# A change to a kernel

A Trainium2 kernel in Tile. Each change is traced through the code before it is run; then its result is given, and at the end why.

## The reference

~~~python
import math
import jax, jax.numpy as jnp
from jax import lax
import numpy as np
D_MODEL = 2048
BATCH = 1
SEQ = 512
DEPTH = 1
CHUNK = 64
Q_BLOCK = 128
HEAD_DIM = 128
D_MIX = D_MODEL
D_SB = D_MIX // 2
D_CH = D_MIX - D_SB
N_HEADS_SB = D_SB // HEAD_DIM
N_HEADS_CH = D_CH // HEAD_DIM
LEFT_CHUNKS = 8
BAND = LEFT_CHUNKS + 1
REL_CLIP = 256
N_REL = REL_CLIP + CHUNK
D_IN = 4 * D_SB + 4 * D_CH
NORM_EPS = 1e-6
NEG_BIG = -1e30
kernel_name = "hybrid_stickbreak_chunkband_trunk"
def rms_norm(x, g):
    xf = x.astype(jnp.float32)
    y = xf * lax.rsqrt(jnp.mean(xf * xf, axis=-1, keepdims=True) + NORM_EPS)
    return (y * g.astype(jnp.float32)).astype(x.dtype)
def split_heads(t, n_heads):
    b, s, _ = t.shape
    return t.reshape(b, s, n_heads, HEAD_DIM).transpose(0, 2, 1, 3)
def merge_heads(t):
    b, h, s, d = t.shape
    return t.transpose(0, 2, 1, 3).reshape(b, s, h * d)
def stick_breaking_attention(q, k, v):
    seq = q.shape[2]
    scale = q.shape[-1] ** -0.5
    outs = []
    for blk in range(seq // Q_BLOCK):
        t0 = blk * Q_BLOCK
        t1 = t0 + Q_BLOCK
        qb = q[:, :, t0:t1]
        kb = k[:, :, :t1]
        vb = v[:, :, :t1]
        z = jnp.einsum('bhtd,bhsd->bhts', qb, kb).astype(jnp.float32) * scale
        t_idx = jnp.arange(t0, t1)[:, None]
        s_idx = jnp.arange(t1)[None, :]
        causal = s_idx < t_idx
        log_stay = jnp.where(causal, jax.nn.log_sigmoid(-z), 0.0)
        after = lax.cumsum(log_stay, axis=3, reverse=True) - log_stay
        w = jnp.where(causal, jnp.exp(jax.nn.log_sigmoid(z) + after), 0.0)
        outs.append(jnp.einsum('bhts,bhsd->bhtd', w.astype(v.dtype), vb))
    return jnp.concatenate(outs, axis=2)
def chunk_band_attention(q, k, v, q_gain, k_gain, rel_table):
    b, h, seq, d = q.shape
    nc = seq // CHUNK
    q = rms_norm(q, q_gain)
    k = rms_norm(k, k_gain)
    qc = q.reshape(b, h, nc, CHUNK, d)
    pad = ((0, 0), (0, 0), (LEFT_CHUNKS * CHUNK, 0), (0, 0))
    kc = jnp.pad(k, pad).reshape(b, h, nc + LEFT_CHUNKS, CHUNK, d)
    vc = jnp.pad(v, pad).reshape(b, h, nc + LEFT_CHUNKS, CHUNK, d)
    band_idx = jnp.arange(nc)[:, None] + jnp.arange(BAND)[None, :]
    kband = kc[:, :, band_idx].reshape(b, h, nc, BAND * CHUNK, d)
    vband = vc[:, :, band_idx].reshape(b, h, nc, BAND * CHUNK, d)
    scores = jnp.einsum('bhcid,bhcpd->bhcip', qc, kband).astype(jnp.float32) * (d ** -0.5)
    i_pos = np.arange(CHUNK)[:, None]
    p_pos = np.arange(BAND * CHUNK)[None, :]
    dist = LEFT_CHUNKS * CHUNK + i_pos - p_pos
    rel_idx = np.clip(dist, -(CHUNK - 1), REL_CLIP) + (CHUNK - 1)
    bias = rel_table.astype(jnp.float32)[:, rel_idx]
    scores = scores + bias[None, :, None]
    valid = jnp.repeat(band_idx >= LEFT_CHUNKS, CHUNK, axis=1)
    scores = jnp.where(valid[None, None, :, None, :], scores, NEG_BIG)
    probs = jax.nn.softmax(scores, axis=-1)
    out = jnp.einsum('bhcip,bhcpd->bhcid', probs.astype(v.dtype), vband)
    return out.reshape(b, h, seq, d)
def setup_inputs(seed: int = 0) -> dict:
    key = jax.random.key(seed)
    ks = jax.random.split(key, 8)
    x = jax.random.normal(ks[0], (BATCH, SEQ, D_MODEL), jnp.float32)
    norm_g = 1.0 + 0.02 * jax.random.normal(ks[1], (DEPTH, D_MODEL), jnp.float32)
    w_in = jax.random.normal(ks[2], (DEPTH, D_MODEL, D_IN), jnp.float32) * D_MODEL ** -0.5
    q_norm_g = 1.0 + 0.02 * jax.random.normal(ks[3], (DEPTH, HEAD_DIM), jnp.float32)
    k_norm_g = 1.0 + 0.02 * jax.random.normal(ks[4], (DEPTH, HEAD_DIM), jnp.float32)
    rel_bias = 0.1 * jax.random.normal(ks[5], (DEPTH, N_HEADS_CH, N_REL), jnp.float32)
    w_out = jax.random.normal(ks[6], (DEPTH, D_MIX, D_MODEL), jnp.float32) * D_MIX ** -0.5
    return {"x": x, "norm_g": norm_g, "w_in": w_in, "q_norm_g": q_norm_g,
            "k_norm_g": k_norm_g, "rel_bias": rel_bias, "w_out": w_out}
def reference(x, norm_g, w_in, q_norm_g, k_norm_g, rel_bias, w_out):
    splits = np.cumsum([D_SB, D_SB, D_SB, D_SB, D_CH, D_CH, D_CH])
    for layer in range(DEPTH):
        h = rms_norm(x, norm_g[layer])
        proj = jnp.einsum('bsd,de->bse', h, w_in[layer])
        qa, ka, va, ga, qb, kb, vb, gb = jnp.split(proj, splits, axis=-1)
        ya = stick_breaking_attention(split_heads(qa, N_HEADS_SB),
                                      split_heads(ka, N_HEADS_SB),
                                      split_heads(va, N_HEADS_SB))
        yb = chunk_band_attention(split_heads(qb, N_HEADS_CH),
                                  split_heads(kb, N_HEADS_CH),
                                  split_heads(vb, N_HEADS_CH),
                                  q_norm_g[layer], k_norm_g[layer], rel_bias[layer])
        mixed = jnp.concatenate([merge_heads(ya) * jax.nn.silu(ga),
                                 merge_heads(yb) * jax.nn.silu(gb)], axis=-1)
        x = x + jnp.einsum('bse,ed->bsd', mixed, w_out[layer])
    return x
_drawn_inputs = setup_inputs
def setup_inputs(seed=0):
    import zlib
    import numpy as np
    out = dict(_drawn_inputs(seed))
    spreads = {}
    factors = {'norm_g': 6.422, 'q_norm_g': 8.0, 'k_norm_g': 8.0, 'rel_bias': 8.0}
    for name, (base, spread) in spreads.items():
        noise = np.random.default_rng([zlib.crc32(name.encode()), seed]).standard_normal(out[name].shape)
        drawn = base * np.exp(spread * noise) if base else spread * noise
        out[name] = __import__('jax').numpy.asarray(drawn.astype(out[name].dtype))
    for name, factor in factors.items():
        out[name] = (out[name] * factor).astype(out[name].dtype)
    return out
~~~

## The kernel

This version passes the check below. Parts that the changes do not touch are left out, as marked.

~~~python
import heapq
from contextlib import ExitStack
import concourse.bass as bass
import concourse.tile as tile
from concourse import mybir
from concourse._compat import with_exitstack
F32 = mybir.dt.float32
F32R = mybir.dt.float32r
BF16 = mybir.dt.bfloat16
AF = mybir.ActivationFunctionType
ALU = mybir.AluOpType
PSUM = bass.MemoryType.PSUM
P = 128
S = 512
D = 2048
NT = S // P
NK = D // P
HD = 128
NH = 8
NG = 8
REL_CLIP = 256
CHUNK = 64
EPS = 1e-6
NEG_BIG = -1e30
SCALE = HD ** -0.5
TABLES = "natural_log_exp_and_others"
H = 256
NP = 7
NU = 4 * NG
NR = 4
NJ = 8
WINOGRAD = (("A11", "B11", 0), ("A12", "B21", 1), ("s3", "T3", 2), ("A22", "T4", 7), ("s1", "T1", 3),
            ("s4", "B22", 6), ("s2", "T2", 4))
LAST = tuple(WINOGRAD[i] for i in (0, 1, 2, 6, 4, 5, 3))
FIRST = tuple(WINOGRAD[i] for i in (0, 1, 6, 2, 4, 3, 5))
PLAIN = (("A11", "B11", 1), ("A11", "B12", 6), ("A21", "B11", 7), ("A21", "B12", 5),
         ("A12", "B21", 1), ("A12", "B22", 6), ("A22", "B21", 7), ("A22", "B22", 5))
ALONE = {1: 0, 6: 1, 7: 2, 5: 3}
BOTH = (("A11", "B1", 1), ("A21", "B1", 7), ("A12", "B2", 1), ("A22", "B2", 7))
COVERS = dict(B1=("B11", "B12"), B2=("B21", "B22"))
TWO = {1: (1, 6), 7: (7, 5)}
TOKENS = dict(B11=0, B21=1, B22=2, T1=3, T3=4, T2=5, T4=6)
SLOT = dict(A11=0, A21=1, s3=1, A12=4, A22=5, s1=8, s2=9, s4=12)
PLAIN_STEPS = 8
SPARE = (5, 6, 7)
WARM = 8
@with_exitstack
def trunk_kernel(ctx: ExitStack, tc: tile.TileContext, xT, xn, wi, wqk, wo, ng, qg, kg, rel, out):
    nc = tc.nc
    cp = ctx.enter_context(tc.tile_pool(name="cp", bufs=1))
    wp = ctx.enter_context(tc.tile_pool(name="wp", bufs=1))
    ps = ctx.enter_context(tc.tile_pool(name="ps", bufs=1, space=PSUM))
    dp = ctx.enter_context(tc.tile_pool(name="dp", bufs=1, space=bass.MemoryType.DRAM))
    ctx.enter_context(tc.manual_schedule())
    act, dve, pe, sp, pool = nc.scalar, nc.vector, nc.tensor, nc.sync, nc.gpsimd
    def single(shape, name, dt=F32):
        return cp.tile(shape, dt, tag=name, name=name)
    def tmp(shape, tag, name, dt=F32, bufs=1):
        return wp.tile(shape, dt, tag=tag, name=name, bufs=bufs)
# ... lines 60 to 70 left out
    R = single([P, S], "R")
    banks = ps.tile([P, 8, S], F32, tag="banks", name="banks")
    halves = banks.rearrange("p a (b c) -> p (a b) c", c=H)
    mixd = [dp.tile([P, S], F32, tag=f"mixd{i}", name=f"mixd{i}") for i in range(2 * NG)]
    sp.dma_start(ng_t, ng)
    clock = [0.0]
    events, ready, waiting = [], dict(PE=[], DVE=[], ACT=[], POOL=[], SP=[]), []
    busy = dict.fromkeys(ready, 0.0)
    held = dict.fromkeys(ready, 0.0)
# ... lines 80 to 82 left out
    def later(t, fn):
        count[0] += 1
        heapq.heappush(events, (t, count[0], fn))
    class Op:
        def __init__(self, engine, cost, fn, due=None, lag=0.0, quick=False):
            self.engine, self.cost, self.fn, self.lag, self.quick = engine, cost, fn, lag, quick
            self.due = due if callable(due) else (lambda d=clock[0] + LATE if due is None else due: d)
            self.hold = False
    LATE = 5.0
    RATE, LANDING = 290e3, 2.4
    def DV(w, fn, due=None, n=1):
        return Op("DVE", (0.075 + 1.04e-3 * w) * n, fn, due)
    def AC(w, fn, due=None, n=1):
        return Op("ACT", (0.085 + 0.85e-3 * w) * n, fn, due)
    def STT(w, fn, due=None):
        return Op("DVE", 0.13 + 1.04e-3 * w, fn, due)
    def M(cost, fn):
        return Op("PE", cost, fn, 0.0)
    def G(cost, fn, due=None):
        return Op("POOL", cost, fn, due)
    def L_(nbytes, fn, due=None):
        return Op("SP", 0.47, fn, due, lag=nbytes)
    def advance(gen, rank):
        r = next(gen, None)
        if r is None:
            return
        if isinstance(r, Op):
            wait = 0.06 if r.engine != "PE" else 1.4 if position[0] < at_step[step_of[NU - 4, 0]] else 0.4
            later(clock[0] + wait, lambda: ready[r.engine].append((r, gen, rank, count[0])))
        else:
            waiting.append((rank, r, gen))
    def spawn(gen, rank=(0,)):
        advance(gen, rank)
    def issue(engine, op):
        op.fn()
        busy[engine] = clock[0] + op.cost
        if op.lag:
            dma_free[0] = max(dma_free[0], clock[0] + op.cost) + op.lag / RATE
            return busy[engine] if op.quick else dma_free[0] + LANDING
        return busy[engine] + (0.17 if engine == "PE" else 0.1)
    def schedule(next_product):
        while True:
            while True:
                go_on = False
                for w in sorted(waiting, key=lambda w: w[0]):
                    if w in waiting and w[1]():
                        waiting.remove(w)
                        advance(w[2], w[0])
                        go_on = True
                if not go_on:
                    break
            for e in ready:
                if busy[e] > clock[0] + 1e-9:
                    continue
                if ready[e]:
                    k = min(ready[e], key=lambda k: (k[0].due(), k[3]))
                    if clock[0] < held[e] - 1e-9 and k[0].due() > clock[0] + 1.5:
                        continue
                    ready[e].remove(k)
# ... lines 142 to 145 left out
                    if op.hold:
                        held[e] = busy[e] + 0.2
                        later(held[e], lambda: None)
                elif e == "PE":
                    op = next_product()
                    if op is not None:
                        later(issue(e, op), op.after)
                        later(busy[e], lambda: None)
            if not events:
                break
            clock[0] = events[0][0]
            while events and events[0][0] <= clock[0] + 1e-9:
                heapq.heappop(events)[2]()
    sequence = list(range(NU))
    sequence[-5:] = [NU - 4, NU - 3, NU - 5, NU - 2, NU - 1]
    steps_ = [(u, r) for u in sequence[2:] for r in range(NR)]
    steps_ = [(u, r) for r in range(NR) for u in range(2)] + steps_
    steps_ += [(NU + q, j) for q in range(4) for j in range(NJ)]
    NS = len(steps_)
    def chunk(u):
        g, kind = u // 4, u % 4
        return (16 if g % 2 else 0) + kind * 4 + g // 2
    def rows(n):
        u, r = steps_[n]
        if u < NU:
            return (wi[chunk(u), h + r // 2, :, r % 2 * 2:r % 2 * 2 + 2, :] for h in (0, 2))
        q, i, h = u - NU, r // 2, r % 2
        return (wo[2 * i + k, q, :, h, :].rearrange("p (a b) -> p a b", b=H) for k in (1, 0))
    program = []
    at_step = {}
    def put(n, a, names):
        at_step.setdefault(n, len(program))
        program.extend((n, x, a) for x in names)
    def plain(u, r):
        return u < 2 or u == NU and r < PLAIN_STEPS
    def alone(u):
        return plain(u, (NR if u < NU else NJ) - 1)
    for n, (u, r) in enumerate(steps_):
        names = (BOTH if u < NU else PLAIN) if plain(u, r) else LAST if r == (NR if u < NU else NJ) - 1 else FIRST if u > NU and r == 0 else WINOGRAD
        if n == 0:
            for kk in range(2):
                put(n, 0, [x + ((kk,),) for x in names])
        elif u < NU:
            put(n, 0, names)
        elif u == NU + 3 and r > NJ - 3:
            if r == NJ - 1:
                for a in range(2):
                    for x in LAST:
                        for n_ in (n - 1, n):
                            put(n_, a, (x,))
        elif r in (0, NJ - 1):
            for a in range(2):
                put(n, a, names)
        else:
            for x in names:
                for a in range(2):
                    put(n, a, (x,))
    at_part, last_use, last_half = {}, {}, {}
    def filled(x):
        return TWO[x[2]] if x[1] in COVERS else (x[2],)
    for k, (n, x, a) in enumerate(program):
        at_part.setdefault((n, SLOT[x[0]] // 8), k)
        last_use[n, SLOT[x[0]] // 8] = k
        for y in filled(x):
            last_half[steps_[n][0], a, y] = k
    having = [[n for n in range(NS) if (n, p_) in at_part] for p_ in range(2)]
    step_of = {s_: n for n, s_ in enumerate(steps_)}
    blocks = [1 if steps_[n][0] >= NU or len(x) > 3 else 2 for n, x, a in program]
    takes = [(0.71 if x[1] in COVERS else 0.37) * b_ for (n, x, a), b_ in zip(program, blocks)]
    begins = [0.0]
    for t_ in takes:
        begins.append(begins[-1] + t_)
    position = [0]
    def need(k, before=0.0):
        return lambda: clock[0] + begins[k] - begins[position[0]] - before
    wt_, whl = {}, {}
    def load(n, i, kk=None):
        if n not in wt_:
            wt_[n] = tmp([P, 14 * P], "wt", f"wt{n}", bufs=3)
        x = slice(0, 2) if kk is None else slice(kk, kk + 1)
        sp.dma_start(wt_[n][:, 2 * i * H:2 * (i + 1) * H].rearrange("p (a b) -> p a b", b=H)[:, x, :], list(rows(n))[i][:, x, :])
        if i and kk != 0:
            done.add(("loading", n))
    def some(x, first, *steps):
        v = x[:, first * P:(first + 1) * P]
        return bass.AP(tensor=v.tensor, offset=v.offset, ap=[v.ap[0]] + [[d * P, 2] for d in steps] + [[1, P]])
    def step_weights(n):
        yield lambda: n == 0 or ("loading", n - 1) in done
        yield lambda: n < 3 or ("split", n - 3, 0) in done and (("split", n - 3, 1) in done or (n - 3, 1) not in at_part)
        k = at_part[n, 0]
        if n < 2:
            for kk in range(2) if n == 0 else (None,):
                for i in range(2):
                    k_ = k + 2 * i + 4 * (kk or 0)
                    yield Op("SP", 0.47, lambda: load(n, i, kk), need(k_, 8), lag=P * (2048 if kk is None else 1024), quick=True)
                    spawn(landed_half(n, k_, i, kk), (0, n, i))
            return
        def both():
            for i in range(2):
                load(n, i)
        yield Op("SP", 0.94, both, need(k, 7), lag=P * 4096)
        if plain(*steps_[n]):
            yield from split(n, 0, k)
        else:
            yield from sums(n, k, at_part[n, 1])
    def landed_half(n, k, i, kk):
        at_ = dma_free[0] + LANDING
        later(at_, lambda: None)
        yield lambda: clock[0] >= at_ - 1e-9
        yield from split(n, 0, k, i, kk)
    def sums(n, k0, k1):
        t = wt_[n]
        yield DV(512, lambda: dve.tensor_tensor(out=some(t, 8, -7, 2), in0=some(t, 5, -5, 2), in1=some(t, 1, 0, 2), op=ALU.add),
                need(k0, 4))
        spawn(split(n, 0, k0), (0, n))
        yield DV(256, lambda: dve.tensor_tensor(out=some(t, 9, 2), in0=some(t, 8, 2), in1=some(t, 0, 2), op=ALU.add), need(k1, 4))
        yield DV(256, lambda: dve.tensor_tensor(out=some(t, 12, 1), in0=some(t, 9, 2), in1=some(t, 4, 2), op=ALU.add), need(k1, 3.5))
        yield from split(n, 1, k1)
    def split(n, part, k, piece=None, kk=None):
        w = (8 * P, 6 * P)[part]
        c = slice(0, w) if piece is None else slice(piece * w // 2, (piece + 1) * w // 2)
        if kk is not None:
            c = slice(c.start + kk * H, c.start + (kk + 1) * H)
        t = wt_[n][:, part * 8 * P + c.start:part * 8 * P + c.stop]
        i = having[part].index(n)
        yield lambda: ((i < 1 or ("hi", having[part][i - 1], part) in done)
                       and (i < 2 or position[0] > last_use[having[part][i - 2], part]))
        def hi():
            if (n, part) not in whl:
                whl[n, part] = [tmp([P, w], f"{x_}{part}", f"{x_}{part}_{n}", F32R, bufs=2) for x_ in ("wh", "wl")]
                done.add(("hi", n, part))
            act.copy(whl[n, part][0][:, c], t)
        yield AC(c.stop - c.start, hi, need(k, 2.6))
        h, l = whl[n, part]
        yield DV(c.stop - c.start, lambda: dve.tensor_tensor(out=l[:, c], in0=t, in1=h[:, c].bitcast(F32), op=ALU.subtract),
                 need(k, 0.5))
        for x in (2,) if part else (0, 1) if piece is None else (piece,):
            done.add(("w", n, x) if kk is None else ("w", n, x, kk))
        if part or all(("w", n, x) in done or all(("w", n, x, y) in done for y in range(2)) for x in range(2)):
            done.add(("split", n, part))
    def weights(n, name, kk=None):
        a, d = SLOT[name], 1 if name == "s4" else 2
        x = whl[n, a // 8]
        a %= 8
        if kk is None:
            return [some(v, a, d) for v in x]
        a = (a + kk * d) * P
        return [v[:, a:a + P] for v in x]
    XH, XL = {}, {}
    XB, xb_tiles = {}, {}
    STAGE = "cq", "ck", "cv", "cg"
    def xb(j):
        tag, i = ("v", j - 6) if j > 5 else (("wth", "wtl")[j // 3], j % 3)
        if tag not in xb_tiles:
            shape = dict(v=[P, 2, S]).get(tag, [P, 13, P])
            xb_tiles[tag] = tmp(shape, tag, f"xb{tag}", F32R)
        t = xb_tiles[tag].rearrange("p a b -> p (a b)")[:, i * S:(i + 1) * S]
        XB[j] = [t[:, :H], t[:, H:]]
        return XB[j]
    def activations(j, mixed):
        if mixed:
            g = j // 2 * 2
            yield lambda: (("store", g, j % 2) in done and ("store", g + 1, j % 2) in done
                           and position[0] > at_step[step_of[NU - 1, j // 2]] + 6)
            yield lambda: all(emptied(t_, NG - 1) for t_ in STAGE[:2]) if j % 2 == 0 else ("scores", 2 * NG - 1) in done
            k = at_step[step_of[NU, j]]
            kt, dt = at_step[step_of[NU + plain(NU, j), j]], 0
        else:
            k = at_step[step_of[0, j // 2]] + (len(BOTH) if j == 1 else 0)
            kt, dt = (at_step[step_of[0, j // 2 + 2]], 8) if j < 4 else (at_step[step_of[2, j // 2]], 0)
        lot = ("stage", j % 2 if mixed else j % 4)
        yield lambda: lot not in done
        done.add(lot)
        if mixed and j % 2:
            rt = tmp([P, 2, 4 * H], "qk", f"x{j}{mixed}")
            r, t = rt[:, 0, :], rt[:, 1, :]
        elif mixed:
            r, t = (tmp([P, 4 * H], t_, f"x{t_}{j}{mixed}") for t_ in STAGE[:2])
        else:
            r, t = tmp([P, 4 * H], STAGE[j % 4], f"x{j}"), None
        h = XH[j] = wp.tile([P, 7, H], F32R, tag=f"xh{j}", name=f"xh{j}", bufs=1)
        l = XL[j] = wp.tile([P, 7, H], F32R, tag=f"xl{j}", name=f"xl{j}", bufs=1)
        f = lambda x: x.rearrange("p a b -> p (a b)")
        a, b = (mixd[NJ + j], mixd[j]) if mixed else (xT[:, j, :], xT[:, j + NJ, :])
        queue, engine = (act, "ACT") if j == 0 and not mixed else (sp, "SP")
        first = lambda: queue.dma_start(r.rearrange("p (a b) -> p a b", b=H)[:, 0:4:3, :], a.rearrange("p (a b) -> p a b", b=H))
        second = lambda: queue.dma_start(r[:, H:3 * H], b)
        one = ("B11",), f(h[:, :1]), f(l[:, :1])
        spawn(raw(j, mixed, Op(engine, 0.47, first, need(k, 10), lag=P * 2048), r, k,
                  [(0, 1) + one] + ([(3, 4, ("B12",)) + ((f(h[:, 6:]), f(l[:, 6:])) if not mixed else (None, None))] if not mixed or plain(NU, j) else []), j, not mixed), (0, 0, j))
        spawn(raw(j, mixed, Op(engine, 0.47, second, need(k, 9), lag=P * 2048), r, k + (4 if mixed else 2),
                  [(1, 3, ("B21", "B22"), f(h[:, 1:3]), f(l[:, 1:3]))], j + NJ, not mixed), (0, 0, j))
        yield lambda: all(("scaled", j, i, mixed) in done for i in (j, j + NJ))
        if mixed:
            two = lambda x: x.rearrange("p (a b) -> p a b", b=H)
            yield DV(512, lambda: dve.tensor_tensor(out=two(t[:, :2 * H]), in0=r[:, None, 3 * H:].to_broadcast([P, 2, H]),
                                                   in1=two(r)[:, 0:3:2, :], op=ALU.subtract), need(kt, dt + 4))
            yield DV(256, lambda: dve.tensor_tensor(out=t[:, 2 * H:3 * H], in0=t[:, :H], in1=r[:, 2 * H:3 * H], op=ALU.subtract), need(kt, dt + 4))
            yield DV(256, lambda: dve.tensor_tensor(out=t[:, 3 * H:], in0=t[:, 2 * H:3 * H], in1=r[:, H:2 * H], op=ALU.add), need(kt, dt + 4))
        else:
# ... lines 346 to 348 left out
            shape = [P, 2, S] if tag == "v" else [P, 13, P]
            t = tmp(shape, tag, f"xt{j}").rearrange("p a b -> p (a b)")[:, :4 * H]
            q = lambda x, i: x[:, i * H:(i + 1) * H]
            g1, g2 = ng_t[:, j:j + 1], ng_t[:, j + NJ:j + NJ + 1]
# ... lines 353 to 356 left out
        if not mixed:
            spawn(released(j, lot), (0, 0, j))
            yield lambda: position[0] >= at_step[step_of[1, j // 2]] + len(BOTH)
        yield AC(1024, lambda: act.copy(f(h[:, 3:]), t), need(kt, dt + 2.6))
        yield DV(1024, lambda: dve.tensor_tensor(out=f(l[:, 3:]), in0=t, in1=f(h[:, 3:]).bitcast(F32), op=ALU.subtract), need(kt, dt + 0.5))
        done.update(("x", j, x, mixed) for x in ("T1", "T2", "T3", "T4"))
        if not mixed:
            done.remove(("sums", tag))
        names = ("B11", "B21") + (("B12",) if not mixed or plain(NU, j) else ())
        yield lambda: all(("x", j, x, mixed) in done for x in names)
        if mixed:
            done.remove(lot)
        done.add(("staged", j, mixed))
    def released(j, lot):
        yield lambda: all(("x", j, x, 0) in done for x in ("B11", "B12", "B21"))
        done.remove(lot)
        done.add(("released", j))
    def raw(j, mixed, load_, r, k, parts, channels, scaled):
        yield load_
        for x in parts:
            g_ = None
            if scaled:
                g_ = ng_t[:, channels:channels + 1]
                if x[2] == ("B12",):
                    s_ = r[:, 3 * H:]
                    if j:
                        yield AC(H, lambda: act.activation(s_, s_, AF.Copy, scale=g_), need(k, 3.5))
                    else:
                        yield DV(H, lambda: dve.tensor_scalar(out=s_, in0=s_, scalar1=g_, scalar2=None, op0=ALU.mult), need(k, 3.5))
                    done.add(("scaled", j, channels, mixed))
                    g_ = None
            spawn(raw_split(j, mixed, r, k, g_, *x), (0, 0, j))
        done.add(("scaled", j, channels, mixed))
    def raw_split(j, mixed, r, k, gain, x0, x1, names, h, l):
        if h is None:
            yield lambda: ("values", 2 * NG - 1) in done
            h, l = xb(j)
        s_ = r[:, x0 * H:x1 * H]
        if gain is None:
            yield AC((x1 - x0) * H, lambda: act.copy(h, s_), need(k, 2.6))
            yield DV((x1 - x0) * H, lambda: dve.tensor_tensor(out=l, in0=s_, in1=h.bitcast(F32), op=ALU.subtract), need(k, 0.5))
        else:
            yield AC((x1 - x0) * H, lambda: act.activation(h, s_, AF.Copy, scale=gain), need(k, 2.6))
            yield STT((x1 - x0) * H, lambda: dve.scalar_tensor_tensor(out=l, in0=s_, scalar=gain, in1=h.bitcast(F32), op0=ALU.mult,
                                                                    op1=ALU.subtract), need(k, 0.5))
        done.update(("x", j, x, mixed) for x in names)
    def three(o, lh, ll, rh, rl, start, stop, **kw):
        pe.matmul(o, lh, rh, start=start, stop=False, **kw)
        pe.matmul(o, lh, rl, start=False, stop=False, **kw)
        pe.matmul(o, ll, rh, start=False, stop=stop, **kw)
    def unit_banks(u, a):
        if alone(u):
            return ((0, 1), (2, 3))[u] if u < NU else ((4, 0), (1, 3))[a]
        if a:
            return 3, 5, 6, 7
        b = 4 * (sequence.index(u) - 1) if u < NU else 4
        return [(b + i) % 5 for i in range(4)]
    def place(u, a, half):
        b = unit_banks(u, a)
        half = ALONE[half] if alone(u) else half
        return b[half // 2] * 2 + half % 2
    next_use, in_bank = {}, {}
    for k in reversed(range(len(program))):
        n, x, a = program[k]
        u = steps_[n][0]
        b = place(u, a, x[2]) // 2
        if in_bank.get(b, (None, 0))[0] not in (None, (u, a)):
            next_use[u, a, b] = in_bank[b][1]
        elif b in in_bank and (in_bank[b][2] is not None):
            next_use[u, a, b] = in_bank[b][2]
        in_bank[b] = (u, a), k, next_use.get((u, a, b))
    begun = set()
    def product(k):
        n, (w, x, half, *some_), a = program[k]
        kks = some_[0] if some_ else (0, 1)
        u, r = steps_[n]
        h = place(u, a, half)
        o = halves[:, h, :]
        start = (u, a, h // 2) not in begun
        begun.add((u, a, h // 2))
        stop = last_half[u, a, half] == k
        if x in COVERS:
            o = banks[:, h // 2, :]
            s_ = dict(B1=slice(0, 7, 6), B2=slice(1, 3))[x]
            act_ = lambda j: (XH[j][:, s_, :], XL[j][:, s_, :])
        else:
            act_ = lambda j: XB[j] if x == "B12" else (XH[j][:, TOKENS[x], :], XL[j][:, TOKENS[x], :])
        if u < NU:
            for kk in kks:
                three(o, *weights(n, w, kk), *act_(2 * r + kk), start and kk == kks[0], stop and kk == 1, skip_group_check=True)
        else:
            t_ = slice(a * P, (a + 1) * P)
            h, l = act_(r)
            three(o, h[:, t_], l[:, t_], *weights(n, w), start, stop, skip_group_check=True)
    holder = {}
    combining = set()
    def next_product():
        k = position[0]
        if k == len(program):
            return
        n, (w, x, half, *some_), a = program[k]
        kks = some_[0] if some_ else (0, 1)
        u, r = steps_[n]
        out_ = u >= NU
        if ("w", n, SLOT[w] // 4 if SLOT[w] < 8 else 2, *(some_[0] if some_ else ())) not in done:
            return
        for j in ((r,) if out_ else [2 * r + kk for kk in kks]):
            if any(("x", j, y, int(out_)) not in done for y in COVERS.get(x, (x,))):
                return
        h = place(u, a, half)
        if out_ and h // 2 in SPARE and (owner or ("values", 2 * NG - 1) not in done):
            return
        if any(holder.get(y, (u, a)) != (u, a) for y in (h, h ^ 1)):
            return
        for y in filled(program[k][1]):
            holder[place(u, a, y)] = u, a
        position[0] += 1
        op = Op("PE", (0.70 if x in COVERS else 0.36) * blocks[k], lambda: product(k))
        def after():
            for y in filled(program[k][1]):
                if last_half[u, a, y] == k:
                    done.add(("product", u, y, a))
            if last_half[u, a, half] == k:
                if (u, a) not in combining:
                    combining.add((u, a))
                    spawn((copied if alone(u) else combine)(u, a), (0, 0))
        op.after = after
        return op
    def result(u, a):
        if u >= NU:
            tag = (("wth", "wtl"), ("cv", "cg"))[u % 2][a]
            yield lambda: ("co", tag) not in done and emptied("cg", NG - 1)
            done.add(("co", tag))
            t = tmp([P, 2, S], tag, f"co{u}_{a}")
            return [t.rearrange("p h (b f c) -> p h b f c", f=2, c=P)[:, :, :, f, :] for f in range(2)], t
        tag = ("cq", "ck", "cv", "cg")[u % 4]
        yield lambda: emptied(tag, u // 4 - 1)
        C[u // 4, u % 4] = t = tmp([P, 2, S], tag, f"c{u}")
        v = t.rearrange("p a (b c) -> p a b c", c=H)
        return [v[:, 0], v[:, 1]], t
    def view(u):
        if u < NU:
            return lambda x: x
        return lambda x: x.rearrange("p (b c) -> p b c", c=P) if len(x.shape) == 2 else x.rearrange("p a (b c) -> p a b c", c=P)
    def pair(u, a, x, y):
        i, j = place(u, a, x), place(u, a, y)
        return halves[:, i:j + 1:j - i, :]
    def copied(u, a):
        v = view(u)
        there = lambda *x: lambda: all(("product", u, y, a) in done for y in x)
        c, t = yield from result(u, a)
        for f, (x, y) in enumerate(((1, 6), (7, 5))):
            yield there(x, y)
            yield AC(512, lambda: act.copy(c[f], v(pair(u, a, x, y))), clock[0] + 1)
            for z in (x, y):
                del holder[place(u, a, z)]
        yield from finish(u, a, t)
    def finish(u, a, t):
        if u < NU:
            done.add(("unit", u))
            return
        rows_ = lambda h: slice((2 * h + a) * P, (2 * h + a + 1) * P)
        qs = slice((u - NU) * S, (u - NU + 1) * S)
        for h in range(2):
            spawn(residual(u, a, t, h, rows_(h), qs), (0, 0))
        yield lambda: all(("stored", u, a, h) in done for h in range(2))
        done.remove(("co", (("wth", "wtl"), ("cv", "cg"))[u % 2][a]))
    def combine(u, a):
        there = lambda *x: lambda: all(("product", u, y, a) in done for y in x)
        def soon(d, half=None):
            t = clock[0] + d
            k = None if half is None else next_use.get((u, a, place(u, a, half) // 2))
            if k is None:
                return t
            wanted = need(k, 1.0)
            return lambda: min(t, wanted())
        one = lambda x: halves[:, place(u, a, x), :]
        v = view(u)
        tag = "bias" if a else "U"
        def free(*names):
            for x in names:
                del holder[place(u, a, x)]
        def urgent(op):
            op.hold = u >= NU
            return op
        yield there(0, 1)
        yield lambda: ("U", tag) not in done
        done.add(("U", tag))
        x = []
        def first():
            x.append(tmp([P, S], tag, "U").rearrange("p (a b) -> p a b", b=H))
            act.copy(x[0], pair(u, a, 0, 1))
        yield AC(512, first, soon(1, 0))
        w = [v(x[0][:, i, :]) for i in range(2)]
        free(0, 1)
        yield there(4)
        c, t = yield from result(u, a)
        yield urgent(DV(256, lambda: dve.tensor_tensor(out=c[0][:, 1], in0=v(one(4)), in1=w[0], op=ALU.add), soon(1, 4)))
        free(4)
        final = u == NU + 3
        xf = [xres[a].rearrange("p h (b f c) -> p h b f c", f=2, c=P)[:, :, :, f, :] for f in range(2)] if final else None
        if final and a:
            spawn(apart(c, w, xf), (0, 0))
        else:
            yield urgent(DV(256, lambda: dve.tensor_tensor(out=c[0][:, 0], in0=w[0], in1=w[1], op=ALU.add), soon(1)))
        yield there(2, 3)
        sub_ = lambda o, i, j: dve.tensor_tensor(out=o, in0=i, in1=j, op=ALU.subtract)
        add_ = lambda o, i, j: dve.tensor_tensor(out=o, in0=i, in1=j, op=ALU.add)
        yield urgent(DV(512, lambda: sub_(v(x[0]), v(pair(u, a, 2, 3)), c[0][:, 1][:, None].to_broadcast(list(v(x[0]).shape))), soon(1, 2)))
        free(2)
        yield urgent(DV(256, lambda: add_(c[1][:, 1], v(one(3)), w[0]), soon(1, 3)))
        free(3)
        if u == NU and PLAIN_STEPS:
            yield there(5)
            yield urgent(DV(256, lambda: add_(c[1][:, 1], c[1][:, 1], v(one(5))), soon(1)))
            free(5)
        if final:
            where = lambda h: out[(2 * h + a) * P:(2 * h + a + 1) * P, (u - NU) * S:(u - NU + 1) * S]
            yield lambda: not a or "c11" in done
            def both_x():
                sub_(w[1], w[1], xf[0][:, 1])
                add_(w[0], w[0], xf[1][:, 0])
            def add_x():
                if not a:
                    add_(c[0][:, 0], c[0][:, 0], xf[0][:, 0])
                add_(c[1][:, 1], c[1][:, 1], xf[1][:, 1])
            yield urgent(DV(256, both_x, soon(0.5), n=2))
            yield urgent(DV(256, add_x, soon(0.8), n=2 - a))
        yield there(6)
        yield urgent(DV(256, lambda: sub_(c[0][:, 1], v(one(6)), w[1]), soon(0.5, 6)))
        free(6)
        if final:
            spawn(stored(lambda: sp.dma_start(where(1), t[:, 1, :])), (0, 0))
        yield there(7)
        yield urgent(DV(256, lambda: add_(c[1][:, 0], v(one(7)), w[0]), soon(0.2, 7)))
        free(7)
        done.remove(("U", tag))
        if final:
# ... lines 595 to 598 left out
    def apart(c, w, xf):
        yield G(0.75, lambda: pool.tensor_tensor(out=c[0][:, 0], in0=w[0], in1=w[1], op=ALU.add), clock[0])
        done.add("c11")
        yield G(0.75, lambda: pool.tensor_tensor(out=c[0][:, 0], in0=c[0][:, 0], in1=xf[0][:, 0], op=ALU.add), clock[0])
        done.add("c11 x")
    def stored(fn):
        yield L_(P * 2048, fn, clock[0])
    def residual(u, a, co, h, rows_, qs):
        op = G(1.2, lambda: pool.dma_start(co[:, h, :], xn_rows(rows_)[:, qs], accum_op=ALU.add))
        yield op
        later_ = clock[0] + 5.0
        later(later_, lambda: None)
        yield lambda: clock[0] >= later_ - 1e-9
        yield L_(P * 2048, lambda: sp.dma_start(out[rows_, qs], co[:, h, :]))
        done.add(("stored", u, a, h))
    def xn_rows(rows_):
        return xn[rows_.start // P]
    xres = {}
    def residual_load(a):
        tag = ("v", "qk")[a]
        yield lambda: position[0] >= at_step[step_of[NU + 1, 1]]
        def fn():
            xres[a] = t = tmp([P, 2, S], tag, f"xres{a}")
            for h in range(2):
                sp.dma_start(t[:, h, :], xn[2 * h + a][:, 3 * S:])
        yield Op("SP", 0.94, fn, None, lag=P * 4096)
        done.add(("xres", a))
    def emptied(tag, g):
        n = head(g, 1)
        k = ("cq", "ck", "cv", "cg").index(tag)
        if g < 0:
            return all(("released", j) in done for j in range(k, NJ, 4))
        if k == 0 and g % 2 and ("read", n, 2) not in done:
            return False
        return (("read", n, 0), ("read", n, 1), ("c_v", g), ("store", g, 1))[k] in done
    def rsqrt(v, y, n):
# ... lines 635 to 639 left out
        def newton():
            dve.tensor_tensor(out=w, in0=y, in1=y, op=ALU.mult)
            dve.tensor_tensor(out=w, in0=w, in1=v, op=ALU.mult)
            dve.tensor_scalar(out=w, in0=w, scalar1=-0.5, scalar2=1.5, op0=ALU.mult, op1=ALU.add)
            dve.tensor_tensor(out=y, in0=y, in1=w, op=ALU.mult)
        yield DV(4, newton, n=5)
        done.remove("nwt")
    def x_stats():
        yield lambda: position[0] > 18
        for t in range(NT):
            for i in range(4):
                k, = yield from buffer("W")
                spawn(x_stat(t, i, k), (0, 1))
                yield lambda: ("stat", t, i, "load") in done
    def x_stat(t, i, k):
        x = []
        def fn():
            x.append(tmp([P, S], "W", "xs", bufs=3))
            sp.dma_start(x[0], xn[t][:, i * S:(i + 1) * S])
            done.add(("stat", t, i, "load"))
        yield L_(P * 2048, fn, 45.0 + 0.1 * (4 * t + i))
        x_, = x
        yield AC(512, lambda: act.activation(x_, x_, AF.Square, accum_out=ssx[:, t * 4 + i:t * 4 + i + 1]), 75.0)
        drop("W", k)
        done.add(("stat", t, i))
    def x_rstd():
        yield lambda: all(("stat", t, i) in done for t in range(NT) for i in range(4))
        def fn():
            dve.tensor_reduce(out=vx, in_=ssx.rearrange("p (a b) -> p a b", b=4), axis=mybir.AxisListType.X, op=ALU.add)
            dve.tensor_scalar(out=vx, in0=vx, scalar1=1.0 / D, scalar2=EPS, op0=ALU.mult, op1=ALU.add)
        yield DV(16, fn, 0.0, n=2)
# ... lines 671 to 673 left out
        ks = yield from buffer("W", 2)
        o = tmp([P, P], "W", "ones", bufs=3)
        d = tmp([P, S], "W", "diag", bufs=3)
        yield G(0.3, lambda: pool.memset(o, 1.0))
        for t in range(NT):
# ... lines 679 to 681 left out
        def spread():
            for t in range(NT):
                s_ = slice(t * P, (t + 1) * P)
                pe.matmul(banks[:, i, s_], o, d[:, s_], start=True, stop=True)
        yield M(1.0, spread)
        for k in ks:
            drop("W", k)
        yield DV(512, lambda: dve.tensor_copy(R, banks[:, i, :]), 0.0)
        give(i)
        done.add("R")
    C = {}
# ... lines 693 to 695 left out
    def take(who):
        yield lambda: len(owner) < len(SPARE)
        i = next(i for i in SPARE if i not in owner)
        owner[i] = who
        return i
    def give(i):
        del owner[i]
    def buffer(tag, n=1):
        ring, most = live[tag], dict(L=1, W=3)[tag]
        yield lambda: not any(ring[i] for i in range(len(ring) + n - most) if i >= 0)
        ring += [True] * n
        return [len(ring) - n + i for i in range(n)]
    def drop(tag, i):
        live[tag][i] = False
    def head(g, h):
        return 2 * g + h
    def qk_of(g, h):
        n = head(g, h)
        yield lambda: ("scores", n - 1) in done if n else ("unit", 1) in done
        if n not in qk:
            qk[n] = tmp([P, 4, S], "qk", f"qk{n}", F32R)
        return qk[n]
    def prep_a(g, kind, h):
        yield lambda: "R" in done and ("unit", 4 * g + kind) in done
        f = C[g, kind][:, h, :]
        if kind:
            yield DV(512, lambda: dve.tensor_tensor(out=f, in0=f, in1=R, op=ALU.mult))
        t = yield from qk_of(g, h)
        yield AC(512, lambda: act.copy(t[:, 2 * kind, :], f))
        yield DV(512, lambda: dve.tensor_tensor(out=t[:, 2 * kind + 1, :], in0=f, in1=t[:, 2 * kind, :].bitcast(F32), op=ALU.subtract))
        done.add(("read", head(g, h), kind))
        done.add(("prep", head(g, h), kind))
    def scores(z, n, b):
        w = P * (b + 1)
        m = max(256, w)
        t = qk[n]
        s_ = slice(b * P, (b + 1) * P)
        three(z[:, :m], t[:, 0, s_], t[:, 1, s_], t[:, 2, :m], t[:, 3, :m], True, True)
    def score(g, h):
        n = head(g, h)
        yield lambda: all(("prep", n, k) in done for k in range(2)) and (n == 0 or ("scores", n - 1) in done)
        for b in range(NT):
# ... lines 738 to 745 left out
            L = tmp([P, S], "L", "L")[:, :w] if g % 2 == 0 else None
            W = tmp([P, S], "W", "W", bufs=3)[:, :w]
# ... lines 748 to 751 left out
    def causal(x, fill):
        pool.affine_select(out=x, in_=x, compare_op=ALU.is_gt, fill=fill, base=0, pattern=[[-1, P]], channel_multiplier=1)
# ... lines 754 to 771 left out
    def causal_log(n, b, x):
        yield G(0.6, lambda: causal(x, 0.0))
        done.add(("log", n, b))
# ... lines 775 to 779 left out
    def prep_b(g, kind, h):
# ... lines 781 to 785 left out
        t_ = tmp([P, S], "L", "tm")
# ... lines 787 to 789 left out
        def turn_(src):
            for t in range(NT):
                pe.transpose(b[:, t * P:(t + 1) * P], src[:, t * P:(t + 1) * P], ident)
        yield M(0.5, lambda: turn_(f))
        def squares():
            for t in range(NT):
                act.activation(t_[:, t * P:(t + 1) * P], b[:, t * P:(t + 1) * P], AF.Square,
                               accum_out=ssq[:, kind, h, t:t + 1])
# ... lines 798 to 802 left out
        def norms():
            dve.tensor_tensor(out=v, in0=ssq[:, kind, h, :], in1=rstd2, op=ALU.mult)
            dve.tensor_scalar(out=v, in0=v, scalar1=1.0 / HD, scalar2=EPS, op0=ALU.mult, op1=ALU.add)
        yield DV(4, norms, n=3)
        yield from rsqrt(v, y, NT)
        yield DV(4, lambda: dve.tensor_tensor(out=y, in0=y, in1=rstd, op=ALU.mult))
        if kind == 0:
            drop("L", k)
            def both():
                dve.tensor_scalar(out=yn[:, h, :], in0=y, scalar1=-1.0, scalar2=None, op0=ALU.mult)
                dve.reciprocal(out=yi[:, h, :], in_=y)
# ... lines 814 to 816 left out
        def scaled():
            for t in range(NT):
                act.activation(t_[:, t * P:(t + 1) * P], b[:, t * P:(t + 1) * P], AF.Copy, scale=y[:, t:t + 1])
# ... lines 820 to 825 left out
    def heads(n, kind, d, x, scale):
        yield AC(512, lambda: act.activation(d[:, 2 * kind, :], x, AF.Copy, scale=scale))
        yield STT(512, lambda: dve.scalar_tensor_tensor(out=d[:, 2 * kind + 1, :], in0=x, scalar=scale, in1=d[:, 2 * kind, :].bitcast(F32),
                                                       op0=ALU.mult, op1=ALU.subtract))
        done.add(("prep", n, kind))
    def prep_q(g, h):
        n = head(g, h)
        yield lambda: "R" in done and ("unit", 4 * g) in done
        d = yield from qk_of(g, h)
        yield from heads(n, 0, d, C[g, 0][:, h, :], qgs)
        done.add(("read", n, 2))
    def load_bias(g, h):
        n = head(g, h)
        before = n - 1 if h else n - 3
        yield lambda: ("unit", 4 * g) in done and (before < 0 or ("soft", before) in done)
        b = tmp([P, S], "bias", "bias")
        row = rel[g // 2 * 2 + h]
        yield L_(P * 2048, lambda: sp.dma_start(b, bass.AP(tensor=row.tensor, offset=row.offset, ap=[[1, P], [1, S]])))
        yield G(0.4, lambda: pool.memset(b[0:CHUNK, 0:CHUNK], NEG_BIG))
        bias[n] = b
# ... lines 846 to 868 left out
        def fn():
            for j in range(b + 1):
                pe.transpose(t[:, j * P:(j + 1) * P], src[:, j * P:(j + 1) * P], ident)
# ... lines 872 to 876 left out
        blocks = slice(b, b + 3 * b + 1, 3)
# ... lines 878 to 881 left out
    def zeros(n):
        def fn():
            for t_ in wT[n]:
                pool.memset(t_[:, 11, :].bitcast(F32), 0.0)
        yield G(0.8, fn)
        done.add(("zeros", n))
# ... lines 888 to 894 left out
        def fn():
            for t in range(NT):
                pe.transpose(b[:, t * P:(t + 1) * P], f[:, t * P:(t + 1) * P], ident)
        yield M(0.5, fn)
        def scaled():
            for t in range(NT):
                act.activation(f[:, t * P:(t + 1) * P], b[:, t * P:(t + 1) * P], AF.Copy, scale=rstd[:, t:t + 1])
# ... lines 902 to 913 left out
        def fn():
            d = vv.pop(n)
            th, tl = wT.pop(n)
            for j in range(NT):
                b0 = min(j, NT - 2)
                a = 3 * j + b0
                m = NT - b0
                f = lambda x: x[:, a:a + m, :].rearrange("p a c -> p (a c)")
                js = slice(j * HD, (j + 1) * HD)
                three(y[:, b0 * P:], d[:, 0, js], d[:, 1, js], f(th), f(tl), j == 0, j == NT - 1)
# ... lines 924 to 941 left out
    def gates(g):
        yield lambda: "R" in done and ("unit", 4 * g + 3) in done
        f = C[g, 3]
        yield DV(1024, lambda: dve.tensor_tensor(out=f, in0=f, in1=R[:, None, :].to_broadcast([P, 2, S]), op=ALU.mult))
        def silu():
            act.activation(f, f, AF.Silu)
            act.preload_act_table_set(TABLES)
        yield Op("ACT", 3.7, silu)
        done.add(("gates", g))
# ... lines 951 to 957 left out
    def constants():
        yield Op("ACT", 1.28, lambda: act.preload_act_table_set(TABLES), -5.0)
        yield lambda: position[0] > 20
        def gains():
            sp.dma_start(qg_t, qg)
            sp.dma_start(kg_t, kg)
        yield Op("SP", 0.94, gains, 25.0)
        yield lambda: position[0] > 60
        yield DV(1, lambda: dve.tensor_scalar(out=qgs, in0=qg_t, scalar1=SCALE, scalar2=None, op0=ALU.mult), 40.0)
# ... lines 967 to 990 left out
    schedule(next_product)
    assert not waiting and position[0] == len(program), (position, [w[0] for w in waiting], owner, live)
def kernel(x, norm_g, w_in, q_norm_g, k_norm_g, rel_bias, w_out):
    import numpy as np
    import concourse.bacc as bacc
    from concourse.bass_utils import run_bass_kernel_spmd
    def a(v):
        return np.asarray(v)
# ... lines 999 to 1015 left out
    aps = {n: nc.dram_tensor(f"in_{n}", v.shape, mybir.dt.from_np(v.dtype), kind="ExternalInput").ap()
           for n, v in ins.items()}
    o = nc.dram_tensor("out", (S, D), F32, kind="ExternalOutput").ap()
# ... lines 1019 to 1023 left out
~~~

## The check

Each version is built for the chip and then run in the instruction-level simulator with its race detector on. The run must end, and the outputs must be finite and agree with the reference within bounds. A version can fail by a data race, a semaphore race, a deadlock, NaN or inf, wrong values, a read of memory that it has not written, or a refusal by the build. The simulator fills memory that was never written with NaN and refuses most reads of bytes that still belong to an earlier tile. Tile gives a tile its slot at its first write; tiles of one tag take their slots in the order in which the code first writes them, while other ready work may be reordered; a deadlock over slots is found when the kernel is built.

## Change 1, to the kernel above

~~~diff
--- before.py
+++ after.py
@@ -1,3 +1,4 @@
+REC=[]
 import heapq
 from contextlib import ExitStack
 import concourse.bass as bass
@@ -114,6 +115,7 @@
     def spawn(gen, rank=(0,)):
         advance(gen, rank)
     def issue(engine, op):
+        REC.append((clock[0], engine, op.cost, position[0]))
         op.fn()
         busy[engine] = clock[0] + op.cost
         if op.lag:
@@ -201,12 +203,14 @@
                 for a in range(2):
                     put(n, a, (x,))
     at_part, last_use, last_half = {}, {}, {}
-    def filled(x):
-        return TWO[x[2]] if x[1] in COVERS else (x[2],)
+    def filled(u, x):
+        if x[1] in COVERS:
+            return TWO[x[2]]
+        return (4, 5) if x[0] == "s2" and not (u == NU and PLAIN_STEPS) else (x[2],)
     for k, (n, x, a) in enumerate(program):
         at_part.setdefault((n, SLOT[x[0]] // 8), k)
         last_use[n, SLOT[x[0]] // 8] = k
-        for y in filled(x):
+        for y in filled(steps_[n][0], x):
             last_half[steps_[n][0], a, y] = k
     having = [[n for n in range(NS) if (n, p_) in at_part] for p_ in range(2)]
     step_of = {s_: n for n, s_ in enumerate(steps_)}
@@ -272,11 +276,11 @@
                        and (i < 2 or position[0] > last_use[having[part][i - 2], part]))
         def hi():
             if (n, part) not in whl:
-                whl[n, part] = [tmp([P, w], f"{x_}{part}", f"{x_}{part}_{n}", F32R, bufs=2) for x_ in ("wh", "wl")]
+                whl[n, part] = tmp([P, 2, w], f"w{part}", f"w{part}_{n}", F32R, bufs=2)
                 done.add(("hi", n, part))
-            act.copy(whl[n, part][0][:, c], t)
+            act.copy(whl[n, part][:, 0, c], t)
         yield AC(c.stop - c.start, hi, need(k, 2.6))
-        h, l = whl[n, part]
+        h, l = whl[n, part][:, 0, :], whl[n, part][:, 1, :]
         yield DV(c.stop - c.start, lambda: dve.tensor_tensor(out=l[:, c], in0=t, in1=h[:, c].bitcast(F32), op=ALU.subtract),
                  need(k, 0.5))
         for x in (2,) if part else (0, 1) if piece is None else (piece,):
@@ -288,10 +292,11 @@
         x = whl[n, a // 8]
         a %= 8
         if kk is None:
-            return [some(v, a, d) for v in x]
+            v = x[:, :, a * P:(a + 1) * P]
+            return bass.AP(tensor=v.tensor, offset=v.offset, ap=list(v.ap[:2]) + [[d * P, 2], [1, P]])
         a = (a + kk * d) * P
-        return [v[:, a:a + P] for v in x]
-    XH, XL = {}, {}
+        return x[:, :, a:a + P]
+    X = {}
     XB, xb_tiles = {}, {}
     STAGE = "cq", "ck", "cv", "cg"
     def xb(j):
@@ -300,8 +305,8 @@
             shape = dict(v=[P, 2, S]).get(tag, [P, 13, P])
             xb_tiles[tag] = tmp(shape, tag, f"xb{tag}", F32R)
         t = xb_tiles[tag].rearrange("p a b -> p (a b)")[:, i * S:(i + 1) * S]
-        XB[j] = [t[:, :H], t[:, H:]]
-        return XB[j]
+        XB[j] = t.rearrange("p (a b) -> p a b", b=H)
+        return t[:, :H], t[:, H:]
     def activations(j, mixed):
         if mixed:
             g = j // 2 * 2
@@ -323,8 +328,8 @@
             r, t = (tmp([P, 4 * H], t_, f"x{t_}{j}{mixed}") for t_ in STAGE[:2])
         else:
             r, t = tmp([P, 4 * H], STAGE[j % 4], f"x{j}"), None
-        h = XH[j] = wp.tile([P, 7, H], F32R, tag=f"xh{j}", name=f"xh{j}", bufs=1)
-        l = XL[j] = wp.tile([P, 7, H], F32R, tag=f"xl{j}", name=f"xl{j}", bufs=1)
+        X[j] = wp.tile([P, 2, 7, H], F32R, tag=f"x{j}", name=f"x{j}", bufs=1)
+        h, l = X[j][:, 0], X[j][:, 1]
         f = lambda x: x.rearrange("p a b -> p (a b)")
         a, b = (mixd[NJ + j], mixd[j]) if mixed else (xT[:, j, :], xT[:, j + NJ, :])
         queue, engine = (act, "ACT") if j == 0 and not mixed else (sp, "SP")
@@ -438,16 +443,22 @@
         if x in COVERS:
             o = banks[:, h // 2, :]
             s_ = dict(B1=slice(0, 7, 6), B2=slice(1, 3))[x]
-            act_ = lambda j: (XH[j][:, s_, :], XL[j][:, s_, :])
+            act_ = lambda j: X[j][:, :, s_, :]
         else:
-            act_ = lambda j: XB[j] if x == "B12" else (XH[j][:, TOKENS[x], :], XL[j][:, TOKENS[x], :])
-        if u < NU:
-            for kk in kks:
-                three(o, *weights(n, w, kk), *act_(2 * r + kk), start and kk == kks[0], stop and kk == 1, skip_group_check=True)
-        else:
-            t_ = slice(a * P, (a + 1) * P)
-            h, l = act_(r)
-            three(o, h[:, t_], l[:, t_], *weights(n, w), start, stop, skip_group_check=True)
+            act_ = lambda j: XB[j] if x == "B12" else X[j][:, :, TOKENS[x], :]
+        some_columns = x not in COVERS and len(filled(u, program[k][1])) > 1
+        for kk in kks if u < NU else (None,):
+            l_, m_ = weights(n, w, kk), act_(2 * r + kk if u < NU else r)
+            if u >= NU:
+                l_, m_ = m_[:, :, a * P:(a + 1) * P], l_
+            first, last = start and kk in (None, kks[0]), stop and kk != 0
+            if some_columns:
+                both = banks[:, h // 2, :]
+                both = both.rearrange("p (a b) -> p a b", a=2) if u < NU else both.rearrange("p (a b c) -> p a b c", a=2, c=P)
+                pe.matmul(both, l_[:, 0], m_, start=first, stop=last, skip_group_check=True)
+                pe.matmul(o if u < NU else o.rearrange("p (a b) -> p a b", b=P), l_[:, 1], m_[:, 0], start=False, stop=last, skip_group_check=True)
+            else:
+                three(o, l_[:, 0], l_[:, 1], m_[:, 0], m_[:, 1], first, last, skip_group_check=True)
     holder = {}
     combining = set()
     def next_product():
@@ -468,12 +479,13 @@
             return
         if any(holder.get(y, (u, a)) != (u, a) for y in (h, h ^ 1)):
             return
-        for y in filled(program[k][1]):
+        for y in filled(u, program[k][1]):
             holder[place(u, a, y)] = u, a
         position[0] += 1
-        op = Op("PE", (0.70 if x in COVERS else 0.36) * blocks[k], lambda: product(k))
+        two = len(filled(u, program[k][1])) > 1
+        op = Op("PE", (0.69 if x in COVERS else 0.347 if two else 0.36) * blocks[k], lambda: product(k))
         def after():
-            for y in filled(program[k][1]):
+            for y in filled(u, program[k][1]):
                 if last_half[u, a, y] == k:
                     done.add(("product", u, y, a))
             if last_half[u, a, half] == k:
@@ -553,6 +565,9 @@
         c, t = yield from result(u, a)
         yield urgent(DV(256, lambda: dve.tensor_tensor(out=c[0][:, 1], in0=v(one(4)), in1=w[0], op=ALU.add), soon(1, 4)))
         free(4)
+        if not (u == NU and PLAIN_STEPS):
+            yield urgent(DV(256, lambda: dve.tensor_tensor(out=c[0][:, 1], in0=v(one(5)), in1=c[0][:, 1], op=ALU.add), soon(1, 5)))
+            free(5)
         final = u == NU + 3
         xf = [xres[a].rearrange("p h (b f c) -> p h b f c", f=2, c=P)[:, :, :, f, :] for f in range(2)] if final else None
         if final and a:
~~~

### Trace

1. The hunks in order.
 - A module list `REC`, appended to in `issue`.
 - `filled(u, x)`: an `s2` product now fills halves 4 and 5.
 - `whl[n, part]`: one tile `[P, 2, w]`, tag `w0`/`w1`, bufs 2, in place of the `wh`/`wl` pair.
 - `weights` returns one AP with the high/low axis at dim 1.
 - `XB[j]` becomes a 3-D view; `xb` returns the two halves.
 - `X[j]`: `[P, 2, 7, H]`, tag `x{j}`, in place of `xh{j}`/`xl{j}`.
 - `product`: `s2` is done by two matmuls, the first over a whole bank.
 - `next_product`: new `filled` arguments and costs.
 - `combine`: adds half 5 into `c[0][:, 1]`, then `free(5)`.

2. `REC.append((clock[0], engine, op.cost, position[0]))` stores Python numbers and the engine's name only. `position` is defined in the enclosing function before `schedule` runs, and `spawn` reaches `issue` only through `schedule`. No instruction changes.

3. Which units have an `s2` product? `plain(u, r)` holds for u < 2 and for u == NU with r < 8, so all 8 steps of NU are plain and use `PLAIN`. Units 2..31 and NU+1..NU+3 use the Winograd lists, each with one `s2` of half 4. The exception in `filled` for NU is therefore never reached, and `combine` never runs for NU, since `alone(NU)` picks `copied`. Half 5 was unused in Winograd units: the list names 0, 1, 2, 7, 3, 6, 4.

4. Banks. `place(u, a, 4) = b[2]*2` and `place(u, a, 5) = b[2]*2 + 1`: one bank, both halves. For u = 2, `sequence.index(2) - 1` = 1, b = 4, banks (4, 0, 1, 2); half 4 is `halves` index 2, half 5 index 3, and `banks[:, 1, :]` covers both. For u = NU+1, a = 1, banks are (3, 5, 6, 7); half 4 is index 12, half 5 index 13, bank 6. Each matches `h // 2`.

5. Could another unit still hold the neighbouring half? The test `for y in (h, h ^ 1)` already covers both halves, and the new loop sets `holder` for 4 and 5. `free(4)` and the added `free(5)` delete both. The guard `if not (u == NU and PLAIN_STEPS)` has the same meaning as the one in `filled`, so neither a missing key nor a leftover holder results.

6. PSUM bits. In a Winograd unit, bank b[2] is written by `s2` only. At its first product `start` is true and `first` goes only to the 512-column matmul. The Trainium skill's PSUM page says a first matmul clears the written-bits of the whole 2 KiB bank and overwrites; here it writes all 512 columns, so every bit becomes set. The second matmul has `start=False` on the 256 columns of `o` and adds. Later steps add in both halves. No other group opens in that bank meanwhile, so no later clear can drop a partial sum.

7. Flags per `kk`. For u < NU, step 2 of a unit: `kks` = (0, 1), and `first` is true only at kk = 0 of the first step. `stop and kk != 0` is true only at kk = 1. For the split step n = 0, `kks` is (0,), then (1,); `start` is false on the second since `begun` holds the bank. For u >= NU, kk is None: `None in (None, kks[0])` is true, `None != 0` is true. These equal the old values. In the `s2` pair the wide matmul carries stop before the narrow one; the PSUM page states that the last flag has no effect, and the group check is skipped.

8. Arithmetic for u < NU. `l_[:, 0]` is high weights, `m_` is `[P, 2, 256]` high and low activations: half 4 gets hi·hi, half 5 hi·lo. Then `l_[:, 1]` times `m_[:, 0]` puts lo·hi into half 4. For u >= NU the swap makes X the stationary `[P, 2, 128]`, weights the moving `[P, 2, 2, 128]`; half 4 gets hi·hi and lo·hi, half 5 hi·lo. The sum of the halves is the old `three`.

9. Slices. Part 1 has w = 768. `s2` has slot 9, 9 % 8 = 1, d = 2: elements 128 and 384 for high, 896 and 1152 for low. The built AP has steps 768, 256, 1 with counts 2, 2, 128, and 1152 + 127 = 1279 < 1536. `s4`, slot 12, d = 1: 512 and 640, ending at 767. With `kk`, `a + kk*d` gives the same blocks. Part 0, A22 slot 5: 640 and 896, ending at 1023.

10. Is the three-free-dim moving operand legal? It has 512 columns, the TensorE limit, its partition comes from dim 0, and every later step stays in the tile row. The SBUF page describes operands with a 4-D layout of step/count pairs; three fit. The output `both` has shape `[P, 2, 2, 128]`, equal to the moving shape, contiguous in one 2 KiB bank. For u < NU both are `[P, 2, 256]`. Nothing printed points to a refusal.

11. B1 in a plain unit: `X[j][:, :, slice(0, 7, 6), :]`, then `[:, 0]` gives rows 0 and 6 of the high part; B2 gives rows 1 and 2. These equal the old slices. `XB[j]` is read only for B12, which the output unit NU uses; `t.rearrange` to `[P, 2, 256]` gives high then low, as `xb` hands them to `raw_split`.

12. First writes. `h, l = X[j][:, 0], X[j][:, 1]` are passed to `raw` as before. A product is admitted only when its `("x", j, y, ...)` marks exist, and these are added after both the ScalarE copy and the VectorE subtraction are issued. The same holds for the `w` marks in `split`: `hi` creates the tile inside its op, and the low half is taken after that op was issued. The wide `s2` read of both planes of token T2 needs ("x", j, "T2"), set after the low write.

13. Slots. `w0` and `w1` have 2 bufs; `hi` for the i-th waits for `position[0] > last_use[having[part][i - 2], part]`, so all readers of i-2 are already issued. `X[j]` gen 2 waits for `position[0] > at_step[step_of[NU - 1, j // 2]] + 6`, which is the seven products of the last reader step. No slot cycle is made by merging two tiles freed together. Bytes: 2·7·256·4 = 14336 replaces 2·7168; `[P, 2, w]` likewise, so the space is unchanged.

14. Names. Tag `x{j}` does not meet a printed `wp` tag; the stage tile's name `x{j}` equals the new tile's name under another tag, just as "U" is a name under tags "U" and "bias" in passing code. Uses of the old names `XH`/`XL` on the left-out lines of `activations` cannot be seen; every printed one is replaced.

15. `combine`: the added VectorE op has one PSUM input, `one(5)`, and one SBUF input, in place on `c[0][:, 1]`. `after` marks 4 and 5 at the same k, so `there(4)` implies half 5 is issued complete. Readers of `c[0][:, 1]` (the 2,3 subtraction) come later in code, and Tile orders them. `free(5)` precedes any next owner.

16. Weighing. No fault was followed to a failure. The riskiest new access is the wide `s2` matmul into halves 4 and 5; it is closed by bank b[2] having no other group, by `holder` and by the added `free(5)`. Left over is the builder's view of the four-dim moving operand and the altered issue times. The forecast is a pass.

Verdict before the run: it passes the check (chance of passing: 83 in 100).

### Result

The version gave wrong values.

~~~text
output 0 (1, 512, 2048): relative error 4.342e-01 (under 2e-2 is asked for); farthest at (0, 169, 1561): 272.818115234375 for -35.682003021240234
~~~

## Trying a fix

The message puts the farthest value at row 169, column 1561: unit NU + 3, a = 1, first half, f = 0, which is `c[0][:, 0]`. For that unit `apart` writes it on POOL as `w[0]` plus `w[1]`, while the (2, 3) subtraction overwrites `x[0]`, the storage of both. Only issue order kept the read first; the wait for "c11" stands after the subtraction. The added VectorE addition of `one(5)` delays `spawn(apart(...))` by about 0.5, past the end of half 3, two products of 0.37 after `s2`. Both operations then become ready together, and `schedule` visits DVE before POOL, so POOL sums overwritten values. A repair can hold the subtraction until "c11". Waiting there fixes the order; spawning `apart` earlier would only restore lucky timing.

~~~diff
--- before.py
+++ after.py
@@ -576,4 +576,5 @@
             yield urgent(DV(256, lambda: dve.tensor_tensor(out=c[0][:, 0], in0=w[0], in1=w[1], op=ALU.add), soon(1)))
         yield there(2, 3)
+        yield lambda: not (final and a) or "c11" in done
         sub_ = lambda o, i, j: dve.tensor_tensor(out=o, in0=i, in1=j, op=ALU.subtract)
         add_ = lambda o, i, j: dve.tensor_tensor(out=o, in0=i, in1=j, op=ALU.add)
~~~

The subtraction can now be issued only after the POOL sum, so Tile sees the read of `w` before the overwrite. "c11" depends on no later operation of `combine`, so the wait closes no cycle, and no tile or space changes. Halves 2 and 3 are held a little longer in the last unit only. A second fault elsewhere could remain, but the reported element lies exactly in this block, which makes a pass likely. Chance of passing: 92 in 100.

The patched version passed the check.

The pass confirms that holding the subtraction for `"c11"` cures the wrong order; the patched version was not run on a chip. The wide `s2` form and the added VectorE addition stay. No valid overlap is given up, since the subtraction overwrites what that Pool sum reads. The later wait before `both_x` is now redundant. The cause's "two products of 0.37" is wrong: `next_product` charges 0.36 each; 0.37 belongs to `takes`.

## Why change 1 failed

The rule comes from the code: the order in which `schedule` emits operations defines the data flow, so Tile orders the accesses faithfully and no race is reported. Before the change, Pool's sum was ready about 0.56 after half 4 was done, and half 3 was done at about 0.72. That margin was the protection. These times are recounted from the printed costs. A chip would execute the same wrong order: harm.

The trace in hindsight. Step 15 stopped short: "Readers of `c[0][:, 1]` (the 2,3 subtraction) come later in code, and Tile orders them." That sentence holds, since one generator issues its operations in textual order, but it covers only the added operation's own operands. An operation of a spawned generator has no such order against the parent's later ones, and no step visited `apart`. Step 16 mentioned "altered issue times" and left them untested. It named the wide `s2` matmul as the riskiest access, and its forecast of a pass was false.

The printed code sufficed: `LAST`, the `DV` and product costs, the 0.06 delay in `advance`, and the order of `dict(PE=[], DVE=[], ACT=[], POOL=[], SP=[])`, which is `ready`.

The arithmetic of steps 6 to 9 holds, and the patched version passes with the wide form kept in both the input and the output units.

To carry over. When an operation is added, removed or given another cost in a generator of a build-time scheduler, check each other generator that shares a buffer with it where at least one of the two writes: without a wait or other condition that orders the two accesses, the modelled costs and the engine order decide which comes first.
